# A change to a kernel

A Trainium2 kernel in Tile for eight cores. Each change is traced through the code before it is run; then its result is given, and at the end why.

## The inputs

From the reference program:

~~~python
D_MODEL = 2048
BATCH = 1
SEQ = 1024
DEPTH = 1
PE_DIM = 256
MIX_WIDTH = D_MODEL
ML_WIDTH = MIX_WIDTH // 2
ML_HEADS = 4
ML_DV = ML_WIDTH // ML_HEADS
ML_DQK = ML_DV // 2
ML_QK = ML_HEADS * ML_DQK
ML_CONV = 4
ML_CHUNK = 64
HG_WIDTH = MIX_WIDTH - ML_WIDTH
HG_EXPAND = 128
HG_HEADS = HG_WIDTH // HG_EXPAND
HG_DV = HG_WIDTH // HG_HEADS
HG_FDIM = HG_HEADS * HG_EXPAND
HG_CHUNK = 64
EPS = 1e-6
SPLIT_SIZES = (ML_QK, ML_QK, ML_WIDTH, ML_WIDTH, ML_WIDTH, ML_HEADS, ML_HEADS,
               HG_FDIM, HG_FDIM, HG_WIDTH, HG_WIDTH)
IN_COLS = sum(SPLIT_SIZES)
kernel_name = "hymba_mlstm_hgrn2_block"
_drawn_inputs = setup_float32
def setup_float32(seed: int = 0) -> dict:
    key = jax.random.key(0)
    ks = jax.random.split(key, 16)
    f32 = jnp.float32
    nrm = lambda k, shape, s: jax.random.normal(k, shape, f32) * s
    x = jax.random.normal(ks[0], (BATCH, SEQ, D_MODEL), f32)
    p = jax.random.normal(ks[1], (DEPTH, BATCH, SEQ, PE_DIM), f32)
    norm_w = 1.0 + nrm(ks[2], (DEPTH, D_MODEL), 0.05)
    w_in = nrm(ks[3], (DEPTH, D_MODEL, IN_COLS), D_MODEL ** -0.5)
    conv_w = nrm(ks[4], (DEPTH, ML_CONV, 2 * ML_QK), ML_CONV ** -0.5)
    conv_b = nrm(ks[5], (DEPTH, 2 * ML_QK), 0.02)
    ml_b_i = nrm(ks[6], (DEPTH, ML_HEADS), 0.1)
    ml_b_f = jnp.linspace(3.0, 6.0, ML_HEADS, dtype=f32)[None, :] + nrm(ks[7], (DEPTH, ML_HEADS), 0.1)
    ml_norm_w = 1.0 + nrm(ks[8], (DEPTH, ML_WIDTH), 0.05)
    hg_lb = nrm(ks[9], (DEPTH + 1, HG_FDIM), 0.1)
    hg_norm_w = 1.0 + nrm(ks[10], (DEPTH, HG_WIDTH), 0.05)
    w_out = nrm(ks[11], (DEPTH, MIX_WIDTH, D_MODEL), MIX_WIDTH ** -0.5)
    pe_norm_w = 1.0 + nrm(ks[12], (DEPTH, D_MODEL), 0.05)
    w_pg = nrm(ks[13], (DEPTH, D_MODEL, D_MODEL), D_MODEL ** -0.5)
    w_pe = nrm(ks[14], (DEPTH, PE_DIM, D_MODEL), PE_DIM ** -0.5)
    final_norm_w = 1.0 + nrm(ks[15], (D_MODEL,), 0.05)
    return {"x": x, "p": p, "norm_w": norm_w, "w_in": w_in, "conv_w": conv_w,
            "conv_b": conv_b, "ml_b_i": ml_b_i, "ml_b_f": ml_b_f, "ml_norm_w": ml_norm_w,
            "hg_lb": hg_lb, "hg_norm_w": hg_norm_w, "w_out": w_out, "pe_norm_w": pe_norm_w,
            "w_pg": w_pg, "w_pe": w_pe, "final_norm_w": final_norm_w}
def setup_float32(seed=0):
    import zlib
    import numpy as np
    out = dict(_drawn_inputs(seed))
    spreads = {}
    factors = {'conv_b': 8.0,
     'ml_b_i': 200.0,
     'ml_norm_w': 6.327,
     'hg_norm_w': 3.356,
     'pe_norm_w': 27.984}
    for name, (base, spread) in spreads.items():
        noise = np.random.default_rng([zlib.crc32(name.encode()), seed]).standard_normal(out[name].shape)
        drawn = base * np.exp(spread * noise) if base else spread * noise
        out[name] = __import__('jax').numpy.asarray(drawn.astype(out[name].dtype))
    for name, factor in factors.items():
        out[name] = (out[name] * factor).astype(out[name].dtype)
    return out
def setup_inputs():
    return {k: jnp.asarray(v).astype(jnp.bfloat16) for k, v in setup_float32(0).items()}
~~~

## The kernel

This version passes the check below.

~~~python
import contextlib
import math
import numpy as np
import ml_dtypes
import concourse.bass as bass
import concourse.tile as tile
from concourse import mybir
from concourse.libnrt import PhysicalAddress, get_dma_mask_from_physical, logical_to_physical_core_id
BF = mybir.dt.bfloat16
F32 = mybir.dt.float32
I32 = mybir.dt.int32
AF = mybir.ActivationFunctionType
OP = mybir.AluOpType
ALL = [list(range(8))]
EPS = 1e-6
LNS = -0.5 * math.log(128.0)
NLV = 8
HALVES = [64, 32, 16, 8, 4, 2, 1]
CORE8 = ("core_a", "core_b", "hbm")
WPG_ORDER = [4, 5, 6, 7, 8, 9, 14, 15, 10, 11, 12, 13, 0, 1, 2, 3]
HEAD4 = ("core_a", "core_b")
def input_shard_spec():
    return {
        "ml_b_i": (None, HEAD4),
        "ml_b_f": (None, HEAD4),
        "ml_norm_w": (None, CORE8),
        "hg_lb": (None, CORE8),
        "hg_norm_w": (None, CORE8),
    }
def _consts():
    t = np.arange(128)
    wm = np.zeros((128, NLV, 128), np.float32)
    mk = np.zeros((128, NLV, 128), np.float32)
    for l, h in enumerate(HALVES):
        for q in range(128):
            mid = (q // (2 * h)) * 2 * h + h
            if q < mid:
                wm[q + 1:mid, l, q] = 1.0
                mk[q, l, mid:mid + h] = 1.0
            else:
                wm[mid:q + 1, l, q] = 1.0
    wm[:, 7, :] = (t[:, None] <= t[None, :])
    mk[:, 7, :] = np.eye(128)
    us = (t[:, None] > t[None, :]).astype(np.float32)
    ident = np.eye(128, dtype=np.float32)
    big = np.where(t[:, None] <= t[None, :], 0.0, 1e30).astype(np.float32)
    bfc = np.concatenate([wm.reshape(128, -1), mk.reshape(128, -1), us, ident, big], axis=1)
    comb = ((t[:, None] % 32) == (t[None, :] % 32)).astype(np.float32)
    comb64 = ((t[:, None] % 64) == (np.arange(64)[None, :])).astype(np.float32)
    fc = np.concatenate([ident, comb, comb64], axis=1).astype(np.float32)
    return bfc.astype(ml_dtypes.bfloat16), fc
def kernel(tc, ins, outs):
    from contextlib import ExitStack
    with ExitStack() as es:
        _kernel(tc, ins, outs, es)
def _kernel(tc, ins, outs, es):
    nc = tc.nc
    V, S, T, P, G = nc.vector, nc.scalar, nc.tensor, nc.sync, nc.gpsimd
    cp = es.enter_context(tc.sbuf_pool(name="cp", bufs=1))
    wp = es.enter_context(tc.sbuf_pool(name="wp", bufs=1))
    sb = es.enter_context(tc.sbuf_pool(name="sb", bufs=1))
    d2 = es.enter_context(tc.sbuf_pool(name="d2", bufs=2))
    fr = es.enter_context(tc.sbuf_pool(name="fr", bufs=3))
    bp = es.enter_context(tc.sbuf_pool(name="bp", bufs=8))
    pj = es.enter_context(tc.psum_pool(name="pj", bufs=2))
    wk = es.enter_context(tc.psum_pool(name="wk", bufs=3))
    ac = es.enter_context(tc.psum_pool(name="ac", bufs=1))
    es.enter_context(tc.manual_schedule(engines={mybir.EngineType.Activation, mybir.EngineType.Pool}))
    def pjt(name):
        return pj.tile([128, 512], F32, name=name, tag="pj")
    def wkt(name, dt=F32, n=512):
        return wk.tile([128, n], dt, name=name, tag="wk")
    def f5(name):
        return fr.tile([128, 512], F32, name=name, tag="f")
    def b5(name):
        return bp.tile([128, 512], BF, name=name, tag="b")
    tab = [None]
    def lnexp():
        if tab[0] != "ln":
            S.preload_act_table_set("natural_log_exp_and_others")
            tab[0] = "ln"
    def sigm(**kw):
        tab[0] = "sig"
        S.activation(func=AF.Sigmoid, **kw)
    xT = [wp.tile([128, 16, 512], BF, name=f"xT{w}", tag=f"xT{w}") for w in range(2)]
    def load_xT(w, q):
        P.dma_start_transpose(out=xT[w][:, 4 * q:4 * q + 4, :],
                              in_=ins["x"][0, 512 * w:512 * w + 512, 512 * q:512 * q + 512])
    for q in range(4):
        load_xT(0, q)
    bfc, fcn = _consts()
    cb = cp.tile([128, bfc.shape[1]], BF, name="cb")
    cf = cp.tile([128, fcn.shape[1]], F32, name="cf")
    cb_d = nc.inline_tensor(bfc, name="cbd")
    cf_d = nc.inline_tensor(fcn, name="cfd")
    WM = cb[:, 0:1024]
    MK = cb[:, 1024:2048]
    US = cb[:, 2048:2176]
    IDB = cb[:, 2176:2304]
    IDF = cf[:, 0:128]
    COMB = cf[:, 128:256]
    COMB64 = cf[:, 256:320]
    BIG = cb[:, 2304:2432]
    S.dma_start(out=cb[:, 2048:2432], in_=cb_d[:, 2048:2432])
    NR = 39
    vr = cp.tile([NR, 128], BF, name="vr")
    G.dma_start(out=vr[0:16, :], in_=ins["norm_w"][0].rearrange("(k p) -> k p", p=128))
    pid_s = S.partition_id()
    wi = ins["w_in"][0].rearrange("(k p) c -> p k c", p=128)
    win = {n: wp.tile([128, 16, 136 if n == "v" else 128], BF, name="w_" + n, tag="w_" + n)
           for n in ("f", "hq", "i", "q", "v", "g", "o", "z")}
    def ldw(eng, pid, n):
        src = {"f": pid * 128 + 5128, "hq": pid * 128 + 4104, "i": pid * 128 + 6152, "g": pid * 128 + 7176,
               "v": pid * 128 + 1024, "o": pid * 128 + 2048, "z": pid * 128 + 3072,
               "q": (pid // 2) * 128 + (pid % 2) * 512}[n]
        eng.dma_start(out=win[n][:, :, 0:128], in_=wi[:, :, bass.ds(src, 128)])
    ldw(S, pid_s, "hq")
    pid_p = P.partition_id()
    pid_g = G.partition_id()
    S.dma_start(out=cf[:], in_=cf_d[:])
    ldw(P, pid_p, "f")
    ldw(P, pid_p, "i")
    xrow = sb.tile([128, 2, 1024], BF, name="xrow", tag="F")
    xr_d = ins["x"][0, 512:1024, :].rearrange("(r t) d -> t r d", r=8)[:, bass.ds(pid_p, 1), :].rearrange("t o d -> t (o d)")
    for h in range(2):
        P.dma_start(out=xrow[64 * h:64 * h + 64, 0, :], in_=xr_d[:, 1024 * h:1024 * h + 1024])
    P.dma_start(out=cb[:, 0:2048], in_=cb_d[:, 0:2048])
    ldw(P, pid_p, "q")
    ldw(P, pid_p, "v")
    P.dma_start(out=win["v"][:, :, 128:136], in_=wi[:, :, 4096:4104])
    ldw(P, pid_p, "g")
    lbr = fr.tile([128, 2, 128], BF, name="lbr", tag="f")
    G.dma_start(out=lbr[:], in_=ins["hg_lb"][:, :].partition_broadcast(128))
    G.dma_start(out=vr[16:32, :], in_=ins["pe_norm_w"][0].rearrange("(k p) -> k p", p=128))
    qc = (pid_g // 2) * 128 + (pid_g % 2) * 512
    G.dma_start(out=vr[32:36, :], in_=ins["conv_w"][0, :, bass.ds(qc, 128)])
    G.dma_start(out=vr[36:37, :], in_=ins["conv_b"][:, bass.ds(qc, 128)])
    G.dma_start(out=vr[37:38, :], in_=ins["ml_norm_w"][:, :])
    G.dma_start(out=vr[38:39, :], in_=ins["hg_norm_w"][:, :])
    gbb = cp.tile([128, 2], BF, name="gbb")
    G.dma_start(out=gbb[:, 0:1], in_=ins["ml_b_i"][0].partition_broadcast(128))
    G.dma_start(out=gbb[:, 1:2], in_=ins["ml_b_f"][0].partition_broadcast(128))
    pid_v = V.partition_id()
    ones_b = cp.tile([128, 128], BF, name="ones_b")
    V.memset(ones_b[:], 1.0)
    epsc = cp.tile([128, 1], F32, name="epsc")
    V.memset(epsc[:], EPS)
    lns = cp.tile([128, 1], F32, name="lns")
    V.memset(lns[:], LNS)
    def rsqrt_dve(x, name):
        it = d2.tile([128, 1], I32, name=name + "_i", tag="rs_i")
        y = d2.tile([128, 1], F32, name=name + "_y", tag="rs_y")
        t = d2.tile([128, 1], F32, name=name + "_t", tag="rs_t")
        V.tensor_scalar(out=it[:], in0=x.bitcast(I32), scalar1=1, scalar2=None, op0=OP.arith_shift_right)
        V.tensor_scalar(out=y[:].bitcast(I32), in0=it[:], scalar1=-1.0, scalar2=float(0x5F3759DF),
                        op0=OP.mult, op1=OP.add)
        for _ in range(2):
            V.scalar_tensor_tensor(out=t[:], in0=y[:], scalar=x, in1=y[:], op0=OP.mult, op1=OP.mult)
            V.tensor_scalar(out=t[:], in0=t[:], scalar1=-0.5, scalar2=1.5, op0=OP.mult, op1=OP.add)
            V.tensor_tensor(out=y[:], in0=y[:], in1=t[:], op=OP.mult)
        return y
    lb = cp.tile([128, 128], F32, name="lb")
    oml = cp.tile([128, 128], F32, name="oml")
    def jkt(name):
        return sb.tile([128, 128], BF, name=name, tag="jk")
    lbd = fr.tile([128, 128], F32, name="lbd", tag="f")
    V.tensor_tensor(out=lbd[:], in0=lbr[:, 0, :], in1=lbr[:, 1, :], op=OP.subtract)
    vc = cp.tile([128, NR], F32, name="vc")
    vtp = wkt("vtp", BF, 1024)
    T.transpose(vtp[:, 0:16], vr[0:16, :], IDB[0:16, 0:16])
    V.tensor_copy(vc[:, 0:16], vtp[:, 0:16])
    RC = cp.tile([128, 2, 4], F32, name="RC")
    RRt = [None, None]
    RR = [None, None]
    def r3(ap):
        return ap.rearrange("p (r t) -> p r t", r=8)
    stp = [None, None]
    def row_squares(w):
        stp[w] = wkt(f"stp{w}")
        for q in range(8):
            t = d2.tile([128, 2, 512], BF, name=f"sq{w}{q}", tag="sq")
            xs = xT[w][:, 2 * q:2 * q + 2, :]
            if w == 0 and q % 2:
                V.tensor_tensor(out=t[:], in0=xs, in1=xs, op=OP.mult)
            else:
                S.activation(out=t[:], in_=xs, func=AF.Square)
            (V if w == 0 else G).tensor_tensor(out=t[:, 0, :], in0=t[:, 0, :], in1=t[:, 1, :], op=OP.add)
            T.matmul(stp[w][:], ones_b[:], t[:, 0, :], start=(q == 0), stop=(q == 7))
            for k in range(2 * q, 2 * q + 2):
                V.tensor_scalar(out=xT[w][:, k, :], in0=xT[w][:, k, :], scalar1=vc[:, k:k + 1], scalar2=None, op0=OP.mult)
    def columns(w):
        jk = jkt(f"rj{w}")
        for c in range(4):
            V.scalar_tensor_tensor(out=jk[:].rearrange("p (r t) -> p r t", r=2), in0=RR[w][:, 2 * c:2 * c + 2, :], scalar=1.0,
                                   in1=IDF.rearrange("p (r t) -> p r t", r=2),
                                   op0=OP.mult, op1=OP.mult, accum_out=RC[:, w, c:c + 1])
    def scale_x(w):
        for k in range(16):
            V.tensor_scalar(out=xT[w][:, k, :], in0=xT[w][:, k, :], scalar1=vc[:, k:k + 1], scalar2=None, op0=OP.mult)
    row_squares(0)
    rr0 = sb.tile([128, 512], F32, name="RR0", tag="RR")
    lnexp()
    S.activation(out=rr0[:], in_=stp[0][:], func=AF.Ln, scale=1.0 / 2048, bias=epsc[:])
    S.activation(out=rr0[:], in_=rr0[:], func=AF.Exp, scale=-0.5)
    RR[0] = r3(rr0[:])
    columns(0)
    rs = cp.tile([128, 1], F32, name="rs")
    S.activation(out=xrow[:, 1, :], in_=xrow[:, 0, :], func=AF.Square, accum_out=rs[:])
    mine = cp.tile([128, 65], F32, name="mine")
    every = cp.tile([128, 8, 65], F32, name="every")
    RR[1] = every[:, :, 0:64]
    rp = wkt("rp")
    T.matmul(rp[:, 0:64], rs[:].to_broadcast([128, 128]), COMB64, start=True, stop=True)
    S.activation(out=mine[:, 0:64], in_=rp[:, 0:64], func=AF.Ln, scale=1.0 / 2048, bias=epsc[:])
    S.activation(out=mine[:, 0:64], in_=mine[:, 0:64], func=AF.Exp, scale=-0.5)
    G.tensor_copy(mine[:, 64:65], xT[0][:, 15, 0:1])
    G.tensor_copy(every[:, 0, 64:65], xT[0][:, 15, 0:1])
    with tc.collective(replica_groups=ALL, shared_outs=[every[:]], sems=1) as c_:
        c_.remote_dma_broadcast_einops(every[:], mine[:], remote_sem=c_.sems[0], repeat="R p f -> S p R f")
        c_.wait_inc(c_.sems[0], 16, acquire=[every[:]])
    G.tensor_copy(xT[1][:, 0, 0:1], every[:, 7, 64:65])
    for q in range(4):
        load_xT(1, q)
    T.transpose(vtp[:, 512:512 + NR], vr[:], IDB[0:NR, 0:NR])
    V.tensor_copy(vc[:, 16:NR], vtp[:, 512 + 16:512 + NR])
    DG = cp.tile([128, 4, 128], BF, name="DG")
    for j in range(4):
        V.tensor_scalar(out=DG[:, j, :], in0=IDB, scalar1=vc[:, 32 + j:33 + j], scalar2=None, op0=OP.mult)
    gb = cp.tile([128, 2], F32, name="gb")
    V.tensor_copy(gb[:], gbb[:])
    sigm(out=lb[:], in_=lbd[:])
    sigm(out=oml[:], in_=lbd[:], scale=-1.0)
    qkp = cp.tile([128, 516], BF, name="qkp")
    V.memset(qkp[:, 0:4], 0.0)
    Sf = cp.tile([128, 128], F32, name="Sf")
    Cf = cp.tile([128, 256], F32, name="Cf")
    mub = cp.tile([128, 6], F32, name="mub")
    V.memset(mub[:], 0.0)
    vx = cp.tile([128, 2, 4, 256], BF, name="vx")
    st = [dict() for _ in range(2)]
    def t512(name, dt=F32, tag=None):
        return sb.tile([128, 512], dt, name=name, tag=tag or name)
    def proj_col(w, n, name):
        ps = pjt(name)
        for k in range(16):
            T.matmul(ps[:], win[n][:, k, 0:128], xT[w][:, k, :], start=(k == 0), stop=(k == 15))
        return ps
    def proj_tok(w, n, name):
        ps = pjt(name)
        for c in range(4):
            for k in range(16):
                T.matmul(ps[:, 128 * c:128 * c + 128], xT[w][:, k, 128 * c:128 * c + 128], win[n][:, k, :],
                         start=(k == 0), stop=(k == 15))
        return ps
    def proj_hg(w):
        d = st[w]
        ps = proj_col(w, "hq", f"phq{w}")
        d["hq"] = d2.tile([128, 512], BF, name=f"hq{w}", tag="hq")
        with tc.high_priority():
            V.tensor_tensor(out=r3(d["hq"][:]), in0=r3(ps[:]), in1=RR[w], op=OP.mult)
        ps = proj_tok(w, "f", f"pf{w}")
        d["sg"] = t512(f"sg{w}", tag="sg")
        for c in range(4):
            S.activation(out=d["sg"][:, 128 * c:128 * c + 128], in_=ps[:, 128 * c:128 * c + 128], func=AF.Copy,
                         scale=RC[:, w, c:c + 1])
        ps = proj_tok(w, "i", f"pi{w}")
        with tc.high_priority():
            V.tensor_tensor(out=vx[:, w, :, 0:128], in0=ps[:].rearrange("p (c e) -> p c e", c=4),
                            in1=RC[:, w, :].unsqueeze(2).to_broadcast([128, 4, 128]), op=OP.mult)
    def proj_ml(w):
        d = st[w]
        ps = proj_col(w, "q", f"pqk{w}")
        with tc.high_priority():
            if w == 1:
                V.tensor_copy(qkp[:, 1:4], qkp[:, 513:516])
            V.tensor_tensor(out=r3(qkp[:, 4:516]), in0=r3(ps[:]), in1=RR[w], op=OP.mult)
        d["gt"] = sb.tile([128, 4, 2], F32, name=f"gt{w}", tag="gt")
        for h in range(2):
            ps = pjt(f"pv{w}{h}")
            p3 = ps[:, 0:272].rearrange("p (c e) -> p c e", c=2)
            for c in range(2):
                for k in range(16):
                    T.matmul(ps[:, 136 * c:136 * c + 136], xT[w][:, k, 256 * h + 128 * c:256 * h + 128 * c + 128],
                             win["v"][:, k, :], start=(k == 0), stop=(k == 15))
            rc = RC[:, w, 2 * h:2 * h + 2].unsqueeze(2)
            pg = p3[:, :, 128:136].rearrange("p c (g h) -> p c g h", g=2)[:, :, :, bass.ds(pid_v // 2, 1)]
            with tc.high_priority():
                V.tensor_tensor(out=vx[:, w, 2 * h:2 * h + 2, 128:256], in0=p3[:, :, 0:128],
                                in1=rc.to_broadcast([128, 2, 128]), op=OP.mult)
                V.tensor_tensor(out=d["gt"][:, 2 * h:2 * h + 2, :], in0=pg.rearrange("p c g o -> p c (g o)"),
                                in1=rc.to_broadcast([128, 2, 2]), op=OP.mult)
    def qk_act(w):
        d = st[w]
        cv = wkt(f"cv{w}")
        for j in range(4):
            T.matmul(cv[:], DG[:, j, :], qkp[:, 1 + j:513 + j], start=(j == 0), stop=(j == 3))
        s_ = b5(f"sqk{w}")
        sigm(out=s_[:], in_=cv[:], bias=vc[:, 36:37])
        o = sb.tile([128, 512], BF, name=f"qk{w}", tag=f"qk{w}")
        V.scalar_tensor_tensor(out=o[:], in0=cv[:], scalar=vc[:, 36:37], in1=s_[:], op0=OP.add, op1=OP.mult)
        both = sb.tile([128, 2, 512], BF, name=f"both{w}", tag="both")
        with tc.collective(replica_groups=ALL, shared_outs=[both[:]], sems=1, stream=f"qk{w}") as c_:
            for arm in tc.SwitchCoreId([mybir.EngineType.Pool], n=512):
                rank = arm.logical % 8
                chip = arm.logical - rank
                tot = 0
                for peer in (rank - rank % 2, rank - rank % 2 + 1):
                    dst = logical_to_physical_core_id(chip + peer, arm.node_id_4)
                    pa = PhysicalAddress.from_phys(dst, node_id=arm.node_id_4)
                    c_.remote_dma(both[:, rank % 2, :], o[:], remote_sem=c_.sems[0], pid=pa.pnc, routing_id=pa.rid,
                                  dma_engine_mask=get_dma_mask_from_physical(int(arm) % 128, dst))
                    mine_ = logical_to_physical_core_id(arm.logical, arm.node_id_4)
                    src = logical_to_physical_core_id(chip + peer, arm.node_id_4)
                    tot += bin(get_dma_mask_from_physical(src, mine_)).count("1")
                c_.wait_inc(c_.sems[0], tot, acquire=[both[:]])
        d["q"], d["k"] = both[:, 0, :], both[:, 1, :]
    def bc4(ap):
        return ap.unsqueeze(1).to_broadcast([128, 4, 128])
    def f_act(w):
        sigm(out=st[w]["sg"][:], in_=st[w]["sg"][:])
    def hgA(w):
        d = st[w]
        m1 = d["sg"]
        m13 = m1[:].rearrange("p (c e) -> p c e", c=4)
        V.tensor_tensor(out=m13, in0=m13, in1=bc4(oml[:]), op=OP.mult)
        V.tensor_tensor(out=m13, in0=m13, in1=bc4(lb[:]), op=OP.add)
        lnexp()
        lf = b5(f"lf{w}")
        S.activation(out=lf[:], in_=m1[:], func=AF.Ln)
        kt = b5(f"kt{w}")
        V.tensor_scalar(out=kt[:], in0=m1[:], scalar1=-1.0, scalar2=1.0, op0=OP.mult, op1=OP.add)
        tp = wkt(f"ktp{w}", BF, 512)
        for c in range(4):
            T.transpose(tp[:, 128 * c:128 * c + 128], kt[:, 128 * c:128 * c + 128], IDB)
        hk = b5(f"hk{w}")
        S.copy(out=hk[:], in_=tp[:])
        F = sb.tile([128, NLV, 512], BF, name=f"F{w}", tag="F")
        dec = sb.tile([128, 4], F32, name=f"dec{w}", tag="dec")
        tl = wkt(f"tl{w}")
        for c in range(4):
            cs = slice(128 * c, 128 * c + 128)
            for hf in range(2):
                ex = wkt(f"ex{w}{c}{hf}")
                T.matmul(ex[:], lf[:, cs], WM[:, 512 * hf:512 * hf + 512], start=True, stop=True)
                S.activation(out=F[:, 4 * hf:4 * hf + 4, cs], in_=ex[:].rearrange("p (l t) -> p l t", l=4), func=AF.Exp)
                if hf:
                    S.activation(out=dec[:, c:c + 1], in_=ex[:, 511:512], func=AF.Exp)
            if c == 0:
                T.matmul(tl[:], US, lf[:], start=True, stop=True)
                kd = b5(f"te{w}")
                S.activation(out=kd[:], in_=tl[:], func=AF.Exp)
                V.tensor_tensor(out=kd[:], in0=kt[:], in1=kd[:], op=OP.mult)
        for l, h in enumerate(HALVES):
            for side, src in ((0, hk), (1, d["hq"])):
                f4 = F[:, l, :].rearrange("p (b s h) -> p b s h", s=2, h=h)[:, :, side, :]
                s4 = src[:].rearrange("p (b s h) -> p b s h", s=2, h=h)[:, :, side, :]
                V.tensor_tensor(out=f4, in0=f4, in1=s4, op=OP.mult)
        V.tensor_tensor(out=F[:, 7, :], in0=F[:, 7, :], in1=d["hq"][:], op=OP.mult)
        ho = ac.tile([128, 512], F32, name=f"ho{w}", tag="ho")
        for c in range(4):
            cs = slice(128 * c, 128 * c + 128)
            first = (w == 0 and c == 0)
            vh = vx[:, w, c, 0:128]
            for hf in range(2):
                g = wkt(f"g{w}{c}{hf}")
                for j in range(4):
                    l = 4 * hf + j
                    if l < 7:
                        T.matmul(g[:, 128 * j:128 * j + 128], F[:, l, cs], F[:, l, cs], start=True, stop=True)
                    else:
                        T.matmul(g[:, 128 * j:128 * j + 128], hk[:, cs], d["hq"][:, cs], start=True, stop=True)
                am = b5(f"am{w}{c}{hf}")
                V.tensor_tensor(out=am[:], in0=g[:], in1=MK[:, 512 * hf:512 * hf + 512], op=OP.mult)
                for j in range(4):
                    l = 4 * hf + j
                    T.matmul(ho[:, cs], vh, am[:, 128 * j:128 * j + 128], start=(l == 0), stop=(first and l == 7))
            if not first:
                T.matmul(ho[:, cs], st[0]["Sb"][:], F[:, 7, cs], start=False, stop=True)
            if not (w == 1 and c == 3):
                su = wkt(f"su{w}{c}")
                T.matmul(su[:, 0:128], kd[:, cs], vh, start=True, stop=True)
                if first:
                    V.tensor_copy(Sf[:], su[:, 0:128])
                else:
                    V.scalar_tensor_tensor(out=Sf[:], in0=Sf[:], scalar=dec[:, c:c + 1], in1=su[:, 0:128],
                                           op0=OP.mult, op1=OP.add)
                sbt = sb.tile([128, 128], BF, name=f"Sb{w}{c}", tag="Sb")
                V.tensor_copy(sbt[:], Sf[:])
                st[0]["Sb"] = sbt
        d["ho"] = ho
    def hgB(w):
        d = st[w]
        ho = d["ho"]
        h2 = b5(f"hsq{w}")
        S.activation(out=h2[:], in_=ho[:], func=AF.Square)
        ss = wkt(f"hss{w}")
        T.matmul(ss[:], ones_b[:], h2[:], start=True, stop=True)
        rr = f5(f"hrr{w}")
        lnexp()
        S.activation(out=rr[:], in_=ss[:], func=AF.Ln, scale=1.0 / 128, bias=epsc[:])
        S.activation(out=rr[:], in_=rr[:], func=AF.Exp, scale=-0.5)
        hn = t512(f"hn{w}", BF, tag="hn")
        V.tensor_tensor(out=hn[:], in0=ho[:], in1=rr[:], op=OP.mult)
        d["hn"] = hn
    def mlA(w):
        d = st[w]
        gt = d["gt"]
        gc = sb.tile([128, 8], F32, name=f"gc{w}", tag="gc")
        V.tensor_scalar(out=gc[:, 0:4], in0=gt[:, :, 0], scalar1=gb[:, 0:1], scalar2=None, op0=OP.add)
        fa = sb.tile([128, 4], F32, name=f"fa{w}", tag="fa")
        V.tensor_scalar(out=fa[:], in0=gt[:, :, 1], scalar1=gb[:, 1:2], scalar2=None, op0=OP.add)
        ab = sb.tile([128, 4], F32, name=f"ab{w}", tag="ab")
        lnexp()
        S.activation(out=ab[:], in_=fa[:], func=AF.Abs)
        S.activation(out=ab[:], in_=ab[:], func=AF.Exp, scale=-1.0)
        S.activation(out=ab[:], in_=ab[:], func=AF.Ln, bias=1.0)
        V.scalar_tensor_tensor(out=gc[:, 4:8], in0=fa[:], scalar=0.0, in1=ab[:], op0=OP.min, op1=OP.subtract)
        d["gc"] = gc
    def mlA2(w):
        d = st[w]
        gc = d["gc"]
        ip = wkt(f"ip{w}")
        lp = wkt(f"lp{w}")
        for c in range(4):
            T.matmul(lp[:, 128 * c:128 * c + 128], gc[:, 4 + c:5 + c].to_broadcast([128, 128]), IDF, start=True, stop=True)
        for c in range(4):
            T.matmul(ip[:, 128 * c:128 * c + 128], gc[:, c:c + 1].to_broadcast([128, 128]), IDF, start=True, stop=True)
        br = f5(f"br{w}")
        V.tensor_tensor_scan(out=br[:], data0=lp[:], data1=cb[:, 0:512], initial=(0.0 if w == 0 else mub[:, 5:6]),
                             op0=OP.add, op1=OP.bypass)
        ar = f5(f"ar{w}")
        V.tensor_tensor(out=ar[:], in0=ip[:], in1=br[:], op=OP.subtract)
        mu = f5(f"mu{w}")
        if w == 1:
            V.tensor_copy(mub[:, 0:1], mub[:, 4:5])
        V.tensor_tensor_scan(out=mu[:], data0=ar[:], data1=ar[:], initial=mub[:, 0:1], op0=OP.max, op1=OP.max)
        V.tensor_copy(mub[:, 1:5], mu[:, 127:512:128])
        V.tensor_copy(mub[:, 5:6], br[:, 511:512])
        acl = sb.tile([128, 4], F32, name=f"acl{w}", tag="acl")
        jk = jkt(f"jk{w}")
        for c in range(4):
            V.scalar_tensor_tensor(out=jk[:], in0=ar[:, 128 * c:128 * c + 128], scalar=1.0, in1=IDF,
                                   op0=OP.mult, op1=OP.mult, accum_out=acl[:, c:c + 1])
        ec = sb.tile([128, 8], F32, name=f"ec{w}", tag="ec")
        V.tensor_tensor(out=ec[:, 0:4], in0=acl[:], in1=mub[:, 1:5], op=OP.subtract)
        V.tensor_tensor(out=ec[:, 4:8], in0=mub[:, 0:4], in1=mub[:, 1:5], op=OP.subtract)
        S.activation(out=ec[:, 0:4], in_=ec[:, 0:4], func=AF.Exp, bias=lns[:])
        S.activation(out=ec[:, 4:8], in_=ec[:, 4:8], func=AF.Exp)
        kp = wkt(f"kp{w}", BF, 512)
        for c in range(4):
            T.transpose(kp[:, 128 * c:128 * c + 128], d["k"][:, 128 * c:128 * c + 128], IDB)
        kw = b5(f"kw{w}")
        for c in range(4):
            cs = slice(128 * c, 128 * c + 128)
            S.activation(out=kw[:, cs], in_=kp[:, cs], func=AF.Copy, scale=ec[:, c:c + 1])
        for c in range(4):
            cs = slice(128 * c, 128 * c + 128)
            V.scalar_tensor_tensor(out=ar[:, cs], in0=mu[:, cs], scalar=acl[:, c:c + 1], in1=BIG,
                                   op0=OP.subtract, op1=OP.max)
        db = b5(f"db{w}")
        S.activation(out=db[:], in_=ar[:], func=AF.Exp, scale=-1.0, bias=lns[:])
        qw = b5(f"wi{w}")
        for c in range(4):
            cs = slice(128 * c, 128 * c + 128)
            S.activation(out=qw[:, cs], in_=mu[:, cs], func=AF.Exp, scale=-1.0, bias=mub[:, c:c + 1])
        V.tensor_tensor(out=qw[:], in0=d["q"], in1=qw[:], op=OP.mult)
        V.tensor_tensor(out=br[:], in0=br[:], in1=mu[:], op=OP.add)
        V.tensor_scalar(out=br[:], in0=br[:], scalar1=-1.0, scalar2=40.0, op0=OP.mult, op1=OP.min)
        S.activation(out=br[:], in_=br[:], func=AF.Exp)
        sp = wkt(f"sp{w}")
        for c in range(4):
            cs = slice(128 * c, 128 * c + 128)
            T.matmul(sp[:, cs], d["k"][:, cs], d["q"][:, cs], start=True, stop=True)
        pm = b5(f"pm{w}")
        V.tensor_tensor(out=pm[:], in0=sp[:], in1=db[:], op=OP.mult)
        num = ac.tile([128, 512], F32, name=f"num{w}", tag="num")
        den = ac.tile([128, 512], F32, name=f"den{w}", tag="den")
        for c in range(4):
            cs = slice(128 * c, 128 * c + 128)
            first = (w == 0 and c == 0)
            T.matmul(num[:, cs], vx[:, w, c, 128:256], pm[:, cs], start=True, stop=first)
            T.matmul(den[:, cs], ones_b[:], pm[:, cs], start=True, stop=first)
            if not first:
                T.matmul(num[:, cs], st[0]["Cb"][:, 0:128], qw[:, cs], start=False, stop=True)
                T.matmul(den[:, cs], st[0]["Cb"][:, 128:256], qw[:, cs], start=False, stop=True)
            if not (w == 1 and c == 3):
                cu = wkt(f"cu{w}{c}")
                T.matmul(cu[:, 0:128], kw[:, cs], vx[:, w, c, 128:256], start=True, stop=True)
                T.matmul(cu[:, 128:256], kw[:, cs], ones_b[:], start=True, stop=True)
                if first:
                    V.tensor_copy(Cf[:], cu[:, 0:256])
                else:
                    V.scalar_tensor_tensor(out=Cf[:], in0=Cf[:], scalar=ec[:, 4 + c:5 + c], in1=cu[:, 0:256],
                                           op0=OP.mult, op1=OP.add)
                cbt = sb.tile([128, 256], BF, name=f"Cb{w}{c}", tag="Cb")
                V.tensor_copy(cbt[:], Cf[:])
                st[0]["Cb"] = cbt
        d["num"], d["den"], d["em"] = num, den, br
    def mlB(w):
        d = st[w]
        num, den, em = d["num"], d["den"], d["em"]
        n2 = b5(f"n2{w}")
        S.activation(out=n2[:], in_=num[:], func=AF.Square)
        da = f5(f"da{w}")
        S.activation(out=da[:], in_=den[:], func=AF.Abs)
        V.tensor_tensor(out=da[:], in0=da[:], in1=em[:], op=OP.max)
        V.scalar_tensor_tensor(out=da[:], in0=da[:], scalar=128.0 * EPS, in1=da[:], op0=OP.mult, op1=OP.mult)
        ss = wkt(f"nss{w}")
        T.matmul(ss[:], ones_b[:], n2[:], start=True, stop=True)
        msg = sb.tile([128, 8, 128], BF, name=f"msg{w}", tag="msg")
        V.tensor_tensor(out=msg[:, :, 64:128], in0=r3(ss[:]), in1=r3(da[:]), op=OP.add)
        S.activation(out=msg[:, :, 0:64], in_=r3(num[:]), func=AF.Copy, scale=vc[:, 37:38])
        d["msg"] = msg
    def gates_mm(w):
        d = st[w]
        for nm in ("g", "o", "z"):
            ps = proj_col(w, nm, f"p{nm}{w}")
            t = t512(f"g{nm}{w}", BF, tag=f"g{nm}")
            with (tc.high_priority() if w == 0 else contextlib.nullcontext()):
                V.tensor_tensor(out=r3(t[:]), in0=r3(ps[:]), in1=RR[w], op=OP.mult)
            d["g" + nm] = t
    def a2a(dst, src):
        with tc.collective(replica_groups=ALL, shared_outs=[dst], sems=1) as c_:
            c_.remote_dma_broadcast_einops(dst, src, remote_sem=c_.sems[0], rearrange="R p S f -> S p R f")
            c_.wait_inc(c_.sems[0], 16, acquire=[dst])
    def gates_act(w):
        d = st[w]
        sgg = b5(f"sgg{w}")
        sigm(out=sgg[:], in_=d["gg"][:])
        sgo = b5(f"sgo{w}")
        sigm(out=sgo[:], in_=d["go"][:])
        sgz = b5(f"sgz{w}")
        sigm(out=sgz[:], in_=d["gz"][:])
        V.tensor_tensor(out=sgg[:], in0=sgg[:], in1=d["gg"][:], op=OP.mult)
        V.tensor_tensor(out=sgz[:], in0=sgz[:], in1=d["gz"][:], op=OP.mult)
        V.tensor_tensor(out=sgz[:], in0=sgz[:], in1=sgo[:], op=OP.mult)
        yb = b5(f"yb{w}")
        V.scalar_tensor_tensor(out=yb[:], in0=d["hn"][:], scalar=vc[:, 38:39], in1=sgg[:], op0=OP.mult, op1=OP.mult)
        d["yh"] = sb.tile([128, 8, 64], BF, name=f"yh{w}", tag=f"yh{w}")
        a2a(d["yh"][:], r3(yb[:]))
        V.tensor_tensor(out=d["msg"][:, :, 0:64], in0=d["msg"][:, :, 0:64], in1=r3(sgz[:]), op=OP.mult)
        mr = sb.tile([128, 8, 128], BF, name=f"mr{w}", tag=f"mr{w}")
        a2a(mr[:], d["msg"][:])
        d["mr"] = mr
    def mlfix(w):
        d = st[w]
        mr = d["mr"]
        ssv = mr[:, :, 64:128].rearrange("p (h s) t -> p h s t", s=2)
        s2 = fr.tile([128, 4, 64], F32, name=f"s2{w}", tag="f")
        V.tensor_tensor(out=s2[:], in0=ssv[:, :, 0, :], in1=ssv[:, :, 1, :], op=OP.add)
        lnexp()
        S.activation(out=s2[:], in_=s2[:], func=AF.Ln, scale=1.0 / 256)
        S.activation(out=s2[:], in_=s2[:], func=AF.Exp, scale=-0.5)
        for s in range(2):
            yv = mr[:, :, 0:64].rearrange("p (h s) t -> p h s t", s=2)[:, :, s, :]
            V.tensor_tensor(out=yv, in0=yv, in1=s2[:], op=OP.mult)
    wout = wp.tile([128, 12, 2048], BF, name="wout")
    wout_b = [None]
    wo_d = ins["w_out"][0].rearrange("(k p) c -> p k c", p=128)
    wg_d = ins["w_pg"][0].rearrange("(k p) c -> p k c", p=128)
    wpg = {}
    pn = cp.tile([64, 2, 256], BF, name="pn")
    fw = cp.tile([128, 512], BF, name="fw")
    pn = cp.tile([64, 2, 256], BF, name="pn")
    def wo(k):
        return wout[:, k - 4, :] if k >= 4 else wout_b[0][:, k, :]
    def load_wout():
        for k in (0, 4, 8):
            G.tensor_copy(wout[:, k, 0:1], st[0]["k"][:, 0:1])
        for q in (2, 3, 1):
            P.dma_start(out=wout[:, 4 * q - 4:4 * q, :], in_=wo_d[:, 4 * q:4 * q + 4, :])
        wout_b[0] = wp.tile([128, 4, 2048], BF, name="wout_b", tag="wob")
        G.tensor_copy(wout_b[0][:, 0, 0:1], st[0]["k"][:, 0:1])
        P.dma_start(out=wout_b[0][:], in_=wo_d[:, 0:4, :])
        for h in range(4):
            P.dma_start(out=fw[32 * h:32 * h + 32, :], in_=ins["final_norm_w"][512 * h:512 * h + 512].partition_broadcast(32))
    def load_wpg4(k0, tag):
        t = wp.tile([128, 4, 2048], BF, name=f"wpg{k0}", tag=tag)
        for j in range(4):
            wpg[k0 + j] = t[:, j, :]
        P.dma_start(out=t[:], in_=wg_d[:, k0:k0 + 4, :])
    def load_wpg(k, tag):
        t = wp.tile([128, 2176 if tag == "w_v" else 2048], BF, name=f"wpg{k}", tag=tag)
        wpg[k] = t[:, 0:2048]
        P.dma_start(out=wpg[k], in_=wg_d[:, k, :])
    xo = [None]
    def load_xo():
        t = wp.tile([128, 4, 512], BF, name="xo", tag="w_z")
        xr = ins["x"][0].rearrange("(w r s t) d -> t r w s d", w=2, r=8, s=2)
        for q in range(4):
            for w in range(2):
                P.dma_start(out=t[32 * q:32 * q + 32, 2 * w:2 * w + 2, :],
                            in_=xr[:, bass.ds(pid_p, 1), w, :, 512 * q:512 * q + 512].rearrange("t o s d -> t (o s) d"))
        xo[0] = t
    esb = cp.tile([128, 4, 512], BF, name="esb")
    def load_wpe():
        wpe = wp.tile([128, 2, 2048], BF, name="wpe", tag="wob")
        P.dma_start(out=pn[:], in_=ins["p"][0, 0].rearrange("(w r t) d -> t r w d", w=2, r=8)[:, bass.ds(pid_p, 1)]
                    .rearrange("t o w d -> t (o w) d"))
        P.dma_start(out=wpe[:], in_=ins["w_pe"][0].rearrange("(k p) c -> p k c", p=128))
        return wpe
    def e_stage(wpe):
        pt = pj.tile([128, 1024], BF, name="pt", tag="pj")
        for w in range(2):
            for k in range(2):
                T.transpose(pt[:, (2 * w + k) * 64:(2 * w + k) * 64 + 64], pn[:, w, 128 * k:128 * k + 128], IDB[0:64, 0:64])
        pT = bp.tile([128, 2, 2, 64], BF, name="pT", tag="b")
        V.tensor_copy(pT[:].rearrange("p a b c -> p (a b c)"), pt[:, 0:256])
        for w in range(2):
            for s in range(2):
                ps = pjt(f"pe{w}{s}")
                for k in range(2):
                    for q in range(4):
                        T.matmul(ps[32 * q:32 * q + 32, :], pT[:, w, k, 32 * s:32 * s + 32], wpe[:, k, 512 * q:512 * q + 512],
                                 start=(k == 0), stop=(k == 1), tile_position=(0, 32 * q))
                S.copy(out=esb[:, 2 * w + s, :], in_=ps[:])
    def rowscale(acc, name):
        pp = wkt(name + "_p")
        T.matmul(pp[:, 0:1], COMB, acc, start=True, stop=True)
        ms = d2.tile([128, 1], F32, name=name + "_m", tag="rs_m")
        V.tensor_scalar(out=ms[:], in0=pp[:, 0:1], scalar1=1.0 / 2048, scalar2=EPS, op0=OP.mult, op1=OP.add)
        return rsqrt_dve(ms[:], name)
    pw = vc[:, 16:32].rearrange("p (q j) -> p j q", q=4)
    obw = [None, None]
    def phase2a(w, s):
        d = st[w]
        u = {}
        d["sub%d" % s] = u
        hp = pjt(f"hp{w}{s}")
        for kk in range(16):
            k = (kk + 8) % 16
            lhs = d["yh"][:, k - 8, 32 * s:32 * s + 32] if k >= 8 else d["mr"][:, k, 32 * s:32 * s + 32]
            for q in range(4):
                T.matmul(hp[32 * q:32 * q + 32, :], lhs, wo(k)[:, 512 * q:512 * q + 512],
                         start=(kk == 0), stop=(kk == 15), tile_position=(0, 32 * q))
        hg2 = d2.tile([128, 2, 512], BF, name=f"hb{w}{s}", tag="sq")
        u["hb"], u["gs"] = hb, _ = hg2[:, 0, :], hg2[:, 1, :]
        u["hT"] = hT = d2.tile([128, 4, 4, 32], BF, name=f"hT{w}{s}", tag="hT")
        V.tensor_tensor(out=hb, in0=hp[:], in1=xo[0][:, 2 * w + s, :], op=OP.add)
        tp = wkt(f"htp{w}{s}", BF, 512)
        for j in range(4):
            T.transpose(tp[:, 128 * j:128 * j + 128], hb[:, 128 * j:128 * j + 128], IDB)
        V.tensor_tensor(out=hT[:], in0=tp[:].rearrange("p (j q t) -> p j q t", j=4, q=4),
                        in1=pw.unsqueeze(3).to_broadcast([128, 4, 4, 32]), op=OP.mult)
    def phase2s(w, s):
        u = st[w]["sub%d" % s]
        gs = u["gs"]
        hss = d2.tile([128, 1], F32, name=f"hss_{w}{s}", tag="hss_")
        S.activation(out=gs, in_=u["hb"], func=AF.Square, accum_out=hss[:])
        u["r1"] = rowscale(hss[:], f"r1{w}{s}")
    def phase2b(w, s):
        u = st[w]["sub%d" % s]
        u["gp"] = gp = pjt(f"gp{w}{s}")
        for i, k in enumerate(WPG_ORDER):
            for q in range(4):
                T.matmul(gp[32 * q:32 * q + 32, :], u["hT"][:, k % 4, k // 4, :], wpg[k][:, 512 * q:512 * q + 512],
                         start=(i == 0), stop=(i == 15), tile_position=(0, 32 * q))
    def phase2c(w, s):
        u = st[w]["sub%d" % s]
        hb, gs, gp = u["hb"], u["gs"], u["gp"]
        fss = d2.tile([128, 1], F32, name=f"fss{w}{s}", tag="fss")
        sigm(out=gs, in_=gp[:], scale=u["r1"][:])
        V.tensor_tensor(out=gs, in0=gs, in1=esb[:, 2 * w + s, :], op=OP.mult)
        V.tensor_tensor(out=hb, in0=hb, in1=gs, op=OP.add)
        S.activation(out=gs, in_=hb, func=AF.Square, accum_out=fss[:])
        r2 = rowscale(fss[:], f"r2{w}{s}")
        V.tensor_tensor(out=hb, in0=hb, in1=fw[:], op=OP.mult)
        if w == 0 and s == 0:
            obt = sb.tile([128, 4, 512], BF, name="ob", tag="F")
            obw[0], obw[1] = obt[:, 0:2, :], obt[:, 2:4, :]
        V.tensor_scalar(out=obw[w][:, s, :], in0=hb, scalar1=r2[:], scalar2=None, op0=OP.mult)
    od = outs[0][0].rearrange("(w r s t) (q c) -> w s q r t c", w=2, r=8, s=2, q=4)
    def out_stage(w, subs, tag):
        n = len(subs)
        src = obw[w][:, subs[0]:subs[0] + n, :]
        ea = nc.dram_tensor(f"ea{tag}", [8, 128, n, 512], BF)
        with tc.collective(replica_groups=ALL, shared_outs=[ea[:]], sems=1, stream=f"out{tag}") as c_:
            for arm in tc.SwitchCoreId([mybir.EngineType.Pool, mybir.EngineType.SP], n=512):
                rank = arm.logical % 8
                chip = arm.logical - rank
                dst = logical_to_physical_core_id(chip, arm.node_id_4)
                pa = PhysicalAddress.from_phys(dst, node_id=arm.node_id_4)
                mask = get_dma_mask_from_physical(int(arm) % 128, dst)
                c_.remote_dma(ea[rank], src, remote_sem=c_.sems[0], pid=pa.pnc, routing_id=pa.rid, dma_engine_mask=mask)
                if rank == 0:
                    tot = 0
                    for o in range(8):
                        o_ = logical_to_physical_core_id(chip + o, arm.node_id_4)
                        tot += bin(get_dma_mask_from_physical(o_, dst)).count("1")
                    c_.wait_inc(c_.sems[0], tot, acquire=[ea[:]])
                    for i, s in enumerate(subs):
                        for q in range(4):
                            P.dma_start(out=od[w, s, q], in_=ea[:, 32 * q:32 * q + 32, i, :])
    wpe_ = load_wpe()
    ldw(P, pid_p, "o")
    ldw(P, pid_p, "z")
    proj_hg(0)
    f_act(0)
    hgA(0)
    proj_ml(0)
    e_stage(wpe_)
    columns(1)
    scale_x(1)
    qk_act(0)
    load_wout()
    mlA(0)
    hgB(0)
    mlA2(0)
    gates_mm(0)
    load_wpg4(0, "xT0")
    mlB(0)
    proj_hg(1)
    gates_act(0)
    f_act(1)
    hgA(1)
    for k, tag in ((4, "w_hq"), (5, "w_f"), (6, "w_i")):
        load_wpg(k, tag)
    proj_ml(1)
    for k, tag in ((7, "w_q"), (8, "w_k"), (9, "w_v")):
        load_wpg(k, tag)
    qk_act(1)
    mlA(1)
    hgB(1)
    mlfix(0)
    mlA2(1)
    gates_mm(1)
    load_wpg(14, "w_g")
    load_wpg(15, "w_o")
    load_xo()
    load_wpg4(10, "xT1")
    mlB(1)
    phase2a(0, 0)
    phase2a(0, 1)
    gates_act(1)
    for s in range(2):
        phase2s(0, s)
    for s in range(2):
        phase2b(0, s)
        phase2c(0, s)
    mlfix(1)
    phase2a(1, 0)
    phase2a(1, 1)
    phase2s(1, 0)
    phase2s(1, 1)
    out_stage(0, [0, 1], "0")
    phase2b(1, 0)
    phase2b(1, 1)
    phase2c(1, 0)
    out_stage(1, [0], "10")
    phase2c(1, 1)
    out_stage(1, [1], "11")
~~~

## The check

Each version is built for the chip and then run in the instruction-level simulator with its race detector on. The run must end, and the outputs must be finite and agree with the reference within bounds. A version can fail by a data race, a semaphore race, a deadlock, NaN or inf, wrong values, a read of memory that it has not written, or a refusal by the build. The simulator fills memory that was never written with NaN and refuses most reads of bytes that still belong to an earlier tile. Tile gives a tile its slot at its first write; tiles of one tag take their slots in the order in which the code first writes them, while other ready work may be reordered; a deadlock over slots is found when the kernel is built. The race detector takes semaphore waits and drains, with what follows from them, as order. Queue order serves between TensorE's matmuls and transposes, except in the row-tile case below; on another engine it does not order a compute instruction's write after an earlier compute instruction's read, whatever the distance. It also counts as data races, when nothing orders them, two engines on one PSUM bank and 32-partition quadrant, reads included; two matmuls from different row tiles of one tiling mode into one bank and quadrant; and two Pool instructions in which different Q7 cores both read or both write the same 16 partitions, the cores being counted from each operand's start partition. A wait on an engine's compute instruction covers its earlier compute instructions. Most reads of SBUF or PSUM bytes last written under another tensor's name are refused, padding included.

## Change 1, to the kernel above

~~~diff
--- before.py
+++ after.py
@@ -195,7 +195,9 @@
                                    in1=IDF.rearrange("p (r t) -> p r t", r=2),
                                    op0=OP.mult, op1=OP.mult, accum_out=RC[:, w, c:c + 1])
     def scale_x(w):
-        for k in range(16):
+        for k in range(12):
+            S.activation(out=xT[w][:, k, :], in_=xT[w][:, k, :], func=AF.Copy, scale=vc[:, k:k + 1])
+        for k in range(12, 16):
             V.tensor_scalar(out=xT[w][:, k, :], in0=xT[w][:, k, :], scalar1=vc[:, k:k + 1], scalar2=None, op0=OP.mult)
     row_squares(0)
     rr0 = sb.tile([128, 512], F32, name="RR0", tag="RR")
@@ -221,13 +223,8 @@
     G.tensor_copy(xT[1][:, 0, 0:1], every[:, 7, 64:65])
     for q in range(4):
         load_xT(1, q)
-    T.transpose(vtp[:, 512:512 + NR], vr[:], IDB[0:NR, 0:NR])
-    V.tensor_copy(vc[:, 16:NR], vtp[:, 512 + 16:512 + NR])
     DG = cp.tile([128, 4, 128], BF, name="DG")
-    for j in range(4):
-        V.tensor_scalar(out=DG[:, j, :], in0=IDB, scalar1=vc[:, 32 + j:33 + j], scalar2=None, op0=OP.mult)
     gb = cp.tile([128, 2], F32, name="gb")
-    V.tensor_copy(gb[:], gbb[:])
     sigm(out=lb[:], in_=lbd[:])
     sigm(out=oml[:], in_=lbd[:], scale=-1.0)
     qkp = cp.tile([128, 516], BF, name="qkp")
@@ -425,6 +422,8 @@
             T.matmul(lp[:, 128 * c:128 * c + 128], gc[:, 4 + c:5 + c].to_broadcast([128, 128]), IDF, start=True, stop=True)
         for c in range(4):
             T.matmul(ip[:, 128 * c:128 * c + 128], gc[:, c:c + 1].to_broadcast([128, 128]), IDF, start=True, stop=True)
+        hp_ = tc.high_priority() if w == 1 else contextlib.nullcontext()
+        hp_.__enter__()
         br = f5(f"br{w}")
         V.tensor_tensor_scan(out=br[:], data0=lp[:], data1=cb[:, 0:512], initial=(0.0 if w == 0 else mub[:, 5:6]),
                              op0=OP.add, op1=OP.bypass)
@@ -435,6 +434,7 @@
             V.tensor_copy(mub[:, 0:1], mub[:, 4:5])
         V.tensor_tensor_scan(out=mu[:], data0=ar[:], data1=ar[:], initial=mub[:, 0:1], op0=OP.max, op1=OP.max)
         V.tensor_copy(mub[:, 1:5], mu[:, 127:512:128])
+        hp_.__exit__(None, None, None)
         V.tensor_copy(mub[:, 5:6], br[:, 511:512])
         acl = sb.tile([128, 4], F32, name=f"acl{w}", tag="acl")
         jk = jkt(f"jk{w}")
@@ -523,22 +523,23 @@
         with tc.collective(replica_groups=ALL, shared_outs=[dst], sems=1) as c_:
             c_.remote_dma_broadcast_einops(dst, src, remote_sem=c_.sems[0], rearrange="R p S f -> S p R f")
             c_.wait_inc(c_.sems[0], 16, acquire=[dst])
-    def gates_act(w):
-        d = st[w]
-        sgg = b5(f"sgg{w}")
-        sigm(out=sgg[:], in_=d["gg"][:])
-        sgo = b5(f"sgo{w}")
-        sigm(out=sgo[:], in_=d["go"][:])
-        sgz = b5(f"sgz{w}")
-        sigm(out=sgz[:], in_=d["gz"][:])
-        V.tensor_tensor(out=sgg[:], in0=sgg[:], in1=d["gg"][:], op=OP.mult)
-        V.tensor_tensor(out=sgz[:], in0=sgz[:], in1=d["gz"][:], op=OP.mult)
-        V.tensor_tensor(out=sgz[:], in0=sgz[:], in1=sgo[:], op=OP.mult)
+    def gates_sig(w):
+        d = st[w]
+        for nm in ("g", "o", "z"):
+            d["sg_" if nm == "g" else "s" + nm] = b5(f"sg{nm}{w}")
+            sigm(out=d["sg_" if nm == "g" else "s" + nm][:], in_=d["g" + nm][:])
+    def gates_h(w):
+        d = st[w]
+        V.tensor_tensor(out=d["sg_"][:], in0=d["sg_"][:], in1=d["gg"][:], op=OP.mult)
         yb = b5(f"yb{w}")
-        V.scalar_tensor_tensor(out=yb[:], in0=d["hn"][:], scalar=vc[:, 38:39], in1=sgg[:], op0=OP.mult, op1=OP.mult)
+        V.scalar_tensor_tensor(out=yb[:], in0=d["hn"][:], scalar=vc[:, 38:39], in1=d["sg_"][:], op0=OP.mult, op1=OP.mult)
+        V.tensor_tensor(out=d["sz"][:], in0=d["sz"][:], in1=d["gz"][:], op=OP.mult)
+        V.tensor_tensor(out=d["sz"][:], in0=d["sz"][:], in1=d["so"][:], op=OP.mult)
         d["yh"] = sb.tile([128, 8, 64], BF, name=f"yh{w}", tag=f"yh{w}")
         a2a(d["yh"][:], r3(yb[:]))
-        V.tensor_tensor(out=d["msg"][:, :, 0:64], in0=d["msg"][:, :, 0:64], in1=r3(sgz[:]), op=OP.mult)
+    def gates_m(w):
+        d = st[w]
+        V.tensor_tensor(out=d["msg"][:, :, 0:64], in0=d["msg"][:, :, 0:64], in1=r3(d["sz"][:]), op=OP.mult)
         mr = sb.tile([128, 8, 128], BF, name=f"mr{w}", tag=f"mr{w}")
         a2a(mr[:], d["msg"][:])
         d["mr"] = mr
@@ -547,10 +548,8 @@
         mr = d["mr"]
         ssv = mr[:, :, 64:128].rearrange("p (h s) t -> p h s t", s=2)
         s2 = fr.tile([128, 4, 64], F32, name=f"s2{w}", tag="f")
-        V.tensor_tensor(out=s2[:], in0=ssv[:, :, 0, :], in1=ssv[:, :, 1, :], op=OP.add)
-        lnexp()
-        S.activation(out=s2[:], in_=s2[:], func=AF.Ln, scale=1.0 / 256)
-        S.activation(out=s2[:], in_=s2[:], func=AF.Exp, scale=-0.5)
+        G.tensor_tensor(out=s2[:], in0=ssv[:, :, 0, :], in1=ssv[:, :, 1, :], op=OP.add)
+        G.tensor_scalar(out=s2[:], in0=s2[:], scalar1=1.0 / 256, scalar2=-0.5, op0=OP.mult, op1=OP.pow)
         for s in range(2):
             yv = mr[:, :, 0:64].rearrange("p (h s) t -> p h s t", s=2)[:, :, s, :]
             V.tensor_tensor(out=yv, in0=yv, in1=s2[:], op=OP.mult)
@@ -614,11 +613,14 @@
                         T.matmul(ps[32 * q:32 * q + 32, :], pT[:, w, k, 32 * s:32 * s + 32], wpe[:, k, 512 * q:512 * q + 512],
                                  start=(k == 0), stop=(k == 1), tile_position=(0, 32 * q))
                 S.copy(out=esb[:, 2 * w + s, :], in_=ps[:])
-    def rowscale(acc, name):
+    def rowscale(acc, name, pool=False):
         pp = wkt(name + "_p")
         T.matmul(pp[:, 0:1], COMB, acc, start=True, stop=True)
         ms = d2.tile([128, 1], F32, name=name + "_m", tag="rs_m")
         V.tensor_scalar(out=ms[:], in0=pp[:, 0:1], scalar1=1.0 / 2048, scalar2=EPS, op0=OP.mult, op1=OP.add)
+        if pool:
+            G.tensor_scalar(out=ms[:], in0=ms[:], scalar1=-0.5, scalar2=None, op0=OP.pow)
+            return ms
         return rsqrt_dve(ms[:], name)
     pw = vc[:, 16:32].rearrange("p (q j) -> p j q", q=4)
     obw = [None, None]
@@ -626,7 +628,7 @@
         d = st[w]
         u = {}
         d["sub%d" % s] = u
-        hp = pjt(f"hp{w}{s}")
+        hp = ac.tile([128, 512], F32, name="hp10", tag="ho") if (w, s) == (1, 0) else pjt(f"hp{w}{s}")
         for kk in range(16):
             k = (kk + 8) % 16
             lhs = d["yh"][:, k - 8, 32 * s:32 * s + 32] if k >= 8 else d["mr"][:, k, 32 * s:32 * s + 32]
@@ -663,7 +665,7 @@
         V.tensor_tensor(out=gs, in0=gs, in1=esb[:, 2 * w + s, :], op=OP.mult)
         V.tensor_tensor(out=hb, in0=hb, in1=gs, op=OP.add)
         S.activation(out=gs, in_=hb, func=AF.Square, accum_out=fss[:])
-        r2 = rowscale(fss[:], f"r2{w}{s}")
+        r2 = rowscale(fss[:], f"r2{w}{s}", pool=(w == 1))
         V.tensor_tensor(out=hb, in0=hb, in1=fw[:], op=OP.mult)
         if w == 0 and s == 0:
             obt = sb.tile([128, 4, 512], BF, name="ob", tag="F")
@@ -691,16 +693,24 @@
                     for i, s in enumerate(subs):
                         for q in range(4):
                             P.dma_start(out=od[w, s, q], in_=ea[:, 32 * q:32 * q + 32, i, :])
+    def late_vectors():
+        vtq = wkt("vtq", BF, 1024)
+        T.transpose(vtq[:, 512:512 + NR], vr[:], IDB[0:NR, 0:NR])
+        V.tensor_copy(vc[:, 16:NR], vtq[:, 512 + 16:512 + NR])
+        for j in range(4):
+            V.tensor_scalar(out=DG[:, j, :], in0=IDB, scalar1=vc[:, 32 + j:33 + j], scalar2=None, op0=OP.mult)
+        V.tensor_copy(gb[:], gbb[:])
     wpe_ = load_wpe()
     ldw(P, pid_p, "o")
     ldw(P, pid_p, "z")
     proj_hg(0)
+    late_vectors()
     f_act(0)
     hgA(0)
     proj_ml(0)
+    scale_x(1)
     e_stage(wpe_)
     columns(1)
-    scale_x(1)
     qk_act(0)
     load_wout()
     mlA(0)
@@ -708,9 +718,11 @@
     mlA2(0)
     gates_mm(0)
     load_wpg4(0, "xT0")
+    gates_sig(0)
     mlB(0)
+    gates_h(0)
+    gates_m(0)
     proj_hg(1)
-    gates_act(0)
     f_act(1)
     hgA(1)
     for k, tag in ((4, "w_hq"), (5, "w_f"), (6, "w_i")):
@@ -728,17 +740,20 @@
     load_wpg(15, "w_o")
     load_xo()
     load_wpg4(10, "xT1")
+    gates_sig(1)
+    gates_h(1)
+    phase2a(0, 0)
     mlB(1)
-    phase2a(0, 0)
+    gates_m(1)
     phase2a(0, 1)
-    gates_act(1)
     for s in range(2):
         phase2s(0, s)
-    for s in range(2):
-        phase2b(0, s)
-        phase2c(0, s)
+    phase2b(0, 0)
+    phase2c(0, 0)
+    phase2b(0, 1)
     mlfix(1)
     phase2a(1, 0)
+    phase2c(0, 1)
     phase2a(1, 1)
     phase2s(1, 0)
     phase2s(1, 1)
~~~

### Trace

1. Hunks in the diff's order.
- `scale_x`: k = 0..11 move to ScalarE `AF.Copy` with `scale=vc[:, k:k + 1]`; 12..15 stay on VectorE. Touches xT[1].
- The early transpose into `vtp[:, 512:...]`, the DG writes and the gb write go; they return in `late_vectors`.
- `mlA2`: high priority around br, ar, mu and two mub copies when w is 1.
- `gates_act` is split into `gates_sig`, `gates_h`, `gates_m`; tag "b".
- `mlfix`: add and `OP.pow` on Pool, without `lnexp`.
- `rowscale(pool=True)`: pow on Pool for r2 of w = 1; tag "rs_m".
- `phase2a(1, 0)`: hp10 in `ac`, tag "ho".
- `late_vectors`: vtq in "wk".
- Main sequence: several calls moved.

2. `scale_x(1)`. The ScalarE operands are bf16 SBUF in and out with an fp32 [128,1] scale, the form that `sg` already uses. At k = 0, 7 and 11 it reads vc columns 0, 7 and 11, and VectorE takes 12 to 15, so each of the 16 planes is scaled once. Columns 0:16 come from `V.tensor_copy(vc[:, 0:16], vtp[:, 0:16])`, far earlier. Can the fixed ScalarE order lock up, since this now stands before the `S.copy` of `e_stage`? It waits for `load_xT(1, q)`, the first of which waits for the Pool copy from `every`, which waits for all cores' `mine`. Those come from ScalarE work placed before. No link leads back to a later ScalarE instruction. proj_hg(1) reads xT[1] later in the trace.

3. `late_vectors`. Who reads vc[:, 16:39], DG or gb before it? proj_hg(0) uses only RR, RC, win and xT[0]. First readers outside it: DG and vc 36 in `qk_act(0)`, gb in `mlA(0)`, vc 37 in `mlB(0)`, vc 38 in `gates_h(0)`, `pw` in phase2a. All follow. vr rows 16..38 are filled by the G DMAs. vtq is [128,1024] bf16, one 2 KiB bank; the transpose writes 512..550 and the copy reads 528..550, so no unwritten byte is read. vtp's last reader is now the copy of 0:16, so its slot of the three in "wk" comes free earlier than before.

4. High priority in `mlA2(1)`. VectorE work may be taken early. Could br1 be written while it depends on older state? Its initial is `mub[:, 5:6]`, written in mlA2(0); `mub[:, 0:1]` is copied from column 4 before the scan, and the `mub[:, 1:5]` write must follow the w = 0 readers in ScalarE (`bias=mub[:, c:c + 1]`). Tile tracks these RAW and WAR pairs by access, whatever the priority. Tag "f", three slots, first writes: hrr1, s2_0, br1, ar1, mu1, da1. br1, ar1, mu1 live together fill three; hrr1 ends at hn, s2_0 ends with mlfix(0)'s multiplies, and da1 comes after ar1 and mu1 have had their last reads. br1 does wait for da0's slot, which dies in mlB(0). No cycle.

5. Gates. `d["sg_"]`, `d["so"]`, `d["sz"]` are distinct from `d["sg"]`, which proj_hg owns; the name "sg_" avoids that clash. gates_h and gates_m use exactly these keys. "b" order for w = 0: kw, db, wi, pm, sgg, sgo, sgz, n2, yb. Eight slots: n2 fills the eighth if kw is first, and yb needs a slot that an earlier one has freed, such as kw0's, last read by the cu matmuls of mlA2(0). For w = 1: kw, db, wi, pm, sgg, sgo, sgz, yb, then n2 in a freed slot; kw1, for one, is dead as well.

6. Table state. mlfix no longer calls `lnexp`. Does any Exp or Ln rely on it? mlA2(1) starts with Exp; before it stand qk_act(1) (sigmoid), mlA(1) with `lnexp`, hgB(1) with `lnexp`, and no sigmoid in between. After gates_sig(0), mlB uses Square, Abs and Copy, and hgA(1) calls `lnexp` after f_act(1). The Trainium skill's ScalarE page says that cheap functions such as relu, copy, identity and abs sit in every set; the order closes the Exp case.

7. `mlfix` on Pool: mr and s2 are SBUF, so the PSUM ban does not apply. (x/256) to the power −0.5 equals the old exp(−0.5 ln(x/256)); x is a sum of squares plus a positive term. All operands start at partition 0, so each Q7 core keeps its 16 partitions. VectorE then multiplies `mr[:, :, 0:64]`, after s2 by a tracked dependency. Pool order is yh0, mr0, qk1, mlfix(0), yh1, mr1, mlfix(1), outs: the same on every core, with mlfix(0) after the a2a that fills mr0. The Trainium skill does not say whether pow is accepted on Pool; nothing printed refuses it.

8. Pool rowscale. `ms` is written by VectorE from PSUM into SBUF, then Pool raises it in SBUF, then VectorE takes it as a scalar pointer. EPS is already added. "rs_m" has two slots, and r2_10 and r2_11 follow r1_10 and r1_11, already spent. out_stage(1,[0]) stands after phase2c(1,0), so Pool reaches the pow before the send.

9. hp10 in "ho". Banks: pj 2, wk 3, ac 3 (ho, num, den), eight as before. ho1 is read by the Square and the hn multiply of hgB(1), long before. One fp32 bank, [128,512]; four column tiles share row position 0.

10. Phase 2 slots, two each. "sq": hb10 needs hb00, done in phase2c(0,0), which precedes phase2a(1,0); hb11 needs hb01, done in phase2c(0,1), which precedes phase2a(1,1). "hT": hT10 needs hT00, spent by phase2b(0,0); hT11 needs hT01, spent by phase2b(0,1). "pj": hp00, hp01, gp00, gp01, hp11, gp10, gp11; hp11 takes gp00's bank after its sigmoid, gp10 takes gp01's after phase2c(0,1), and gp11 takes hp11's. Had hp10 stayed in pj it would only have shifted this. "rs_y": r1_00, r1_01, r2_00, r2_01, r1_10, r1_11; r2_01 follows the sigmoid that reads r1_01.

11. Weighing. No step left a fault. The riskiest new access is hb10 written while phase2c(0,1) is still pending; it is closed by `phase2c(0, 0)` standing before `phase2a(1, 0)`, which frees the slot it takes. The second is the late write of vc[:, 16:NR], closed by its place before `qk_act(0)`. A refusal of pow on Pool remains a small open risk. The forecast is that the version passes.

Verdict before the run: it passes the check (chance of passing: 83 in 100).

### Result

The version was refused by the build.

~~~text
AssertionError: tensor_scalar on nc.gpsimd: op0=mult and op1=pow must each be one of bypass, add, subtract, mult, max, min, is_equal, is_gt, is_ge, is_le, is_lt, the Pool engine's TENSOR_SCALAR op set (neuron-cc: NCC_IXCG966 "Instruction engine check failed (Pool)"; a bit-vector op pair is a Vector-engine-only form there, NCC_IBIR766). not_equal and the bit-vector ops run on nc.vector.tensor_scalar; divide, pow, mod and abs_max on neither engine's tensor_scalar
~~~

## Trying a fix

The build refuses a `tensor_scalar` on `nc.gpsimd` with `op0=mult` and `op1=pow`. That pair is the `s2` line that the change put in `mlfix` in place of `lnexp()`, Ln and Exp. Step 7 had left pow on Pool as an open risk. The listed Pool set lacks pow, and the message adds that neither engine's `tensor_scalar` takes it, so moving the line to VectorE would not help. `rowscale(pool=True)` has the same slip with `op0=OP.pow`, reached by both `phase2c(1, s)`. A repair must supply the power -0.5 without pow in a `tensor_scalar`. For `s2` the proven Ln and Exp pair does so on the same shape, while the add stays on Pool. For `ms`, `rsqrt_dve` already serves every other row scale, so the Pool branch goes.

~~~diff
--- before.py
+++ after.py
@@ -550,5 +550,7 @@
         s2 = fr.tile([128, 4, 64], F32, name=f"s2{w}", tag="f")
         G.tensor_tensor(out=s2[:], in0=ssv[:, :, 0, :], in1=ssv[:, :, 1, :], op=OP.add)
-        G.tensor_scalar(out=s2[:], in0=s2[:], scalar1=1.0 / 256, scalar2=-0.5, op0=OP.mult, op1=OP.pow)
+        lnexp()
+        S.activation(out=s2[:], in_=s2[:], func=AF.Ln, scale=1.0 / 256)
+        S.activation(out=s2[:], in_=s2[:], func=AF.Exp, scale=-0.5)
         for s in range(2):
             yv = mr[:, :, 0:64].rearrange("p (h s) t -> p h s t", s=2)[:, :, s, :]
@@ -614,12 +616,9 @@
                                  start=(k == 0), stop=(k == 1), tile_position=(0, 32 * q))
                 S.copy(out=esb[:, 2 * w + s, :], in_=ps[:])
-    def rowscale(acc, name, pool=False):
+    def rowscale(acc, name):
         pp = wkt(name + "_p")
         T.matmul(pp[:, 0:1], COMB, acc, start=True, stop=True)
         ms = d2.tile([128, 1], F32, name=name + "_m", tag="rs_m")
         V.tensor_scalar(out=ms[:], in0=pp[:, 0:1], scalar1=1.0 / 2048, scalar2=EPS, op0=OP.mult, op1=OP.add)
-        if pool:
-            G.tensor_scalar(out=ms[:], in0=ms[:], scalar1=-0.5, scalar2=None, op0=OP.pow)
-            return ms
         return rsqrt_dve(ms[:], name)
     pw = vc[:, 16:32].rearrange("p (q j) -> p j q", q=4)
@@ -666,5 +665,5 @@
         V.tensor_tensor(out=hb, in0=hb, in1=gs, op=OP.add)
         S.activation(out=gs, in_=hb, func=AF.Square, accum_out=fss[:])
-        r2 = rowscale(fss[:], f"r2{w}{s}", pool=(w == 1))
+        r2 = rowscale(fss[:], f"r2{w}{s}")
         V.tensor_tensor(out=hb, in0=hb, in1=fw[:], op=OP.mult)
         if w == 0 and s == 0:
~~~

No pow is left. `mlfix(1)` now puts Ln and Exp on ScalarE before `phase2c(0, 1)`; they wait for mr1, whose sends need only earlier ScalarE work, so no cycle arises, and the next sigmoid gets its own table. In "rs_y", r2_10 and r2_11 take the slots of r1_10 and r1_11, each already read by its sigmoid. The remaining risk is a second fault in the many moved calls that the refusal hid, such as the Pool add. Chance of passing: 80 in 100.

The patched version passed the check.

The run shows that the check finds nothing else in the lines that stay: the Pool add and the moved calls passed together, on no chip, and no run tested a hunk alone. The patch cures the fault. It gives up the Pool powers for `s2` and `ms` and the removal of `lnexp()` from `mlfix`; the rest of the change stays. No further pow line is printed.

## Why change 1 failed

The rule comes from the message: each op of a Pool `tensor_scalar` must belong to that engine's TENSOR_SCALAR set, and pow is outside it. Before the change, the -0.5 powers came from `Ln` and `Exp` on ScalarE or from `rsqrt_dve` on VectorE, neither of which uses pow. `mlfix(0)` is called before any `phase2c(1, ...)`, so the build stopped before it reached the second line.

On a chip. The build refuses this version, so no program exists and nothing reaches a chip.

The trace in hindsight. Step 7 reached the line and let it go with "nothing printed refuses it". That rested on the absence of a rule. It checked memory space, partitions and the arithmetic of the power, but not whether the op belongs to that instruction on that engine. Step 8 did the same with `op0=OP.pow`, checking operand spaces, slots and order but not the op, and step 11 reduced both to "a small open risk" beside its sentence "No step left a fault", which was false.

The printed code gave a reason to doubt: before the change no line used pow. `rsqrt_dve` builds an inverse square root from a bit trick and two refinement rounds, and `mlfix` took it through `Ln` and `Exp`. That is a hint rather than proof; the op set itself is printed only in the message.

The order and slot arguments of steps 8 and 10 agree with the run of the patched version, though `ms` now goes through `rsqrt_dve`. In step 5 both lists omit the "b" tiles of `hgA`, `qk_act` and `hgB`, and the w = 0 list also that of `e_stage`; this does not bear on the refusal. Step 2 calls bf16 SBUF in and out "the form that `sg` already uses", but `sg` is an fp32 tile copied from fp32 PSUM, so only `AF.Copy` with an fp32 [128,1] scale is shared; this does not bear on the refusal either.

To carry over. When a change moves arithmetic to Pool's `tensor_scalar`, check each of op0 and op1 against that instruction's op set: pow is outside it. The message rules pow, divide, mod and abs_max out of VectorE's `tensor_scalar` too, so changing the engine does not help with those; not_equal and the bit-vector ops do run there. An op that no earlier line of the kernel uses is an open question, not a closed one, and should be searched for at every place where the change adds it.
